# A change to a kernel

A Trainium2 kernel in raw Bass. Each change is traced through the code before it is run; then its result is given, and at the end why.

## The inputs

From the reference program:

~~~python
D_MODEL = 1024
BATCH = 1
SEQ = 512
DEPTH = 1
HEAD_DIM = 64
PLE_DIM = 256
RMS_EPS = 1e-6
DIL_HEADS = 8
DIL_PATTERNS = ((128, 1), (512, 4), (2048, 16))
DIL_BLOCK = 128
NSA_HEADS = 8
NSA_KV_HEADS = 2
CMP_BLOCK = 32
CMP_STRIDE = 16
CMP_HIDDEN = 256
SLC_BLOCK = 64
SLC_TOP_N = 16
SLC_FORCE = 1e9
WIN_SIZE = 512
WIN_BLOCK = 128
NSA_Q_CHUNK = 64
N_EXPERTS = 64
TOP_K = 8
N_GROUPS = 8
TOP_GROUPS = 4
EXPERT_HIDDEN = 256
SHARED_HIDDEN = 256
ROUTED_SCALE = 2.5
MOE_BLOCK = 256
A_WIDTH = DIL_HEADS * HEAD_DIM
B_WIDTH = NSA_HEADS * HEAD_DIM
KV_WIDTH = NSA_KV_HEADS * HEAD_DIM
IN_SIZES = (A_WIDTH, A_WIDTH, A_WIDTH, B_WIDTH, KV_WIDTH, KV_WIDTH, KV_WIDTH, KV_WIDTH, KV_WIDTH, KV_WIDTH, 3 * NSA_HEADS, D_MODEL, D_MODEL)
IN_COLS = sum(IN_SIZES)
kernel_name = "hybrid_dilated_nsa_moe_block"
~~~

The reference program's inputs, by name, type and shape:

~~~text
x: float32 [1, 512, 1024]
p: float32 [1, 1, 512, 256]
g_mix: float32 [1, 1024]
w_in: float32 [1, 1024, 4888]
cmp_pos_k: float32 [1, 32, 64]
cmp_w1_k: float32 [1, 2048, 256]
cmp_b1_k: float32 [1, 256]
cmp_w2_k: float32 [1, 256, 64]
cmp_pos_v: float32 [1, 32, 64]
cmp_w1_v: float32 [1, 2048, 256]
cmp_b1_v: float32 [1, 256]
cmp_w2_v: float32 [1, 256, 64]
w_branch_a: float32 [1, 512, 1024]
w_branch_b: float32 [1, 512, 1024]
w_out: float32 [1, 1024, 1024]
g_ffn: float32 [1, 1024]
w_router: float32 [1, 1024, 64]
router_bias: float32 [1, 64]
w_gate: float32 [1, 64, 1024, 256]
w_up: float32 [1, 64, 1024, 256]
w_down: float32 [1, 64, 256, 1024]
ws_gate: float32 [1, 1024, 256]
ws_up: float32 [1, 1024, 256]
ws_down: float32 [1, 256, 1024]
g_ple: float32 [1, 1024]
w_ple_gate: float32 [1, 1024, 1024]
w_ple: float32 [1, 256, 1024]
g_final: float32 [1024]
~~~

## The kernel

This version passes the check below. Parts that the changes do not touch are left out, as marked.

~~~python
from contextlib import ExitStack
import numpy as np
import concourse.bass as bass
from concourse import mybir
F32 = mybir.dt.float32
F32R = mybir.dt.float32r
I32 = mybir.dt.int32
BF16 = mybir.dt.bfloat16
ALU = mybir.AluOpType
ACT = mybir.ActivationFunctionType
AX_X = mybir.AxisListType.X
P = 128
S = 512
D = 1024
NT = S // P
KD = D // P
DH = 64
# ... lines 18 to 26 left out
COL_GB = COL_GA + D
# ... lines 28 to 43 left out
PASSES = ((0, 0), (0, 1), (1, 0))
# ... lines 45 to 51 left out
TWO_PARTS = ("q4", "q5", "q6", "q7")
# ... lines 53 to 56 left out
def layouts(inputs):
# ... lines 58 to 60 left out
    for name, c in PIECES:
        cols = list(range(c, c + DH)) + list(range(c + 4 * DH, c + 5 * DH)) if name in TWO_PARTS else slice(c, c + P)
        front.append(by_partitions(w_in[:, cols]))
    heads = wb.reshape(2, 4, DH, D).transpose(0, 2, 1, 3).reshape(P, 4, D)
    for m in range(KD):
        cols = slice(m * P, (m + 1) * P)
        front.append(np.concatenate([by_partitions(wa[:, cols]), heads[:, :, cols].reshape(P, -1)], axis=1))
# ... lines 68 to 121 left out
def build(nc, a, dbg=None):
# ... lines 123 to 125 left out
    xn2_d = nc.dram_tensor("xn2_rows", (S, D), F32, kind="Internal").ap()
    rows_d = nc.dram_tensor("expert_rows", (S * 8, D), F32, kind="Internal").ap()
    ctx = ExitStack()
    with ctx:
# ... lines 130 to 138 left out
        Y0 = H0 + NT * D
        G0 = Y0 + NT * D
# ... lines 141 to 149 left out
        h = sb("h", H0, [P, NT, D])
        y = sb("y", Y0, [P, NT, D])
# ... lines 152 to 160 left out
        bank = [ps(f"bank{i}", [P, 512]) for i in range(8)]
# ... lines 162 to 176 left out
        PIECE = {n: i for i, (n, _) in enumerate(pieces)}
# ... lines 178 to 182 left out
        for n, b_ in enumerate(buf_of):
# ... lines 184 to 186 left out
        for n, (name, _) in enumerate(pieces):
# ... lines 188 to 196 left out
        for n, (name, _) in enumerate(pieces):
# ... lines 198 to 221 left out
        def norm_sums(dve, t, src, junk, msum):
            return nc.vector.tensor_tensor_reduce(out=junk, in0=src, in1=src, scale=1.0 / D, scalar=EPS,
                                                  op0=ALU.mult, op1=ALU.add, accum_out=msum[:, t:t + 1])
# ... lines 225 to 244 left out
        F = {n: sem("f_" + n) for n in "done evicted scored biased exped scaled transposed copied values y_out".split()}
# ... lines 246 to 258 left out
        last_unit = {p_: max(i for i, u in enumerate(units) if u["pair"] == p_) for p_ in range(8)}
        first_unit = {p_: min(i for i, u in enumerate(units) if u["pair"] == p_) for p_ in range(8)}
# ... lines 261 to 274 left out
        for f, v in enumerate(products):
# ... lines 276 to 280 left out
        for f, v in enumerate(products):
# ... lines 282 to 369 left out
        def front_tensor(pe):
            def part(f, j):
# ... lines 372 to 375 left out
                if v[0] == "wide":
# ... lines 377 to 379 left out
                    for k in range(2 * j, 2 * j + 2):
                        for i, (zx, zw) in enumerate(PASSES):
                            last = nc.tensor.matmul(out[:, :], w6_hl[:, slot_at[n], zw, k, :], x_hl[:, zx, k, :],
                                                    start=k + i == 0, stop=k == KD - 1 and i == 2)
                elif v[0] == "rows":
# ... lines 385 to 388 left out
                    for k in range(4 * (j % 2), 4 * (j % 2) + 4):
                        for i, (zx, zw) in enumerate(PASSES):
                            last = nc.tensor.matmul(out[:, (t % 2) * 256:(t % 2) * 256 + 256], x_hl[:, zx, k, t * P:(t + 1) * P],
                                                    w6_hl[:, slot_at[n]:slot_at[n] + 2, zw, k, :], start=k + i == 0, stop=k == KD - 1 and i == 2)
                else:
                    if j == 0:
                        pe.wait_ge(s_hg, 2)
                    for k in range(2 * j, 2 * j + 2):
                        for i, (zx, zw) in enumerate(PASSES):
                            last = nc.tensor.matmul(out[0:24, :], gn_hl[:, zw, k, :], x_hl[:, zx, k, :], start=k + i == 0, stop=k == KD - 1 and i == 2)
                if j == 3:
                    last.then_inc(F["done"], 1)
            def scores(i):
# ... lines 402 to 407 left out
                for t in range(NT) if u["br"] == 0 else (u["qt"],):
                    for hh in range(2):
                        rows = slice(64 * hh, 64 * hh + 64)
# ... lines 411 to 446 left out
            for k, zx in [(0, 0), (1, 0), (0, 1), (1, 1)] + [(k, zx) for zx in range(2) for k in range(2, KD)]:
                pe.wait_ge((s_hi, s_lo)[zx], k + 1)
                if (k, zx) == (0, 0):
                    pe.wait_ge(s_split, 1)
                for zw in range(2 - zx):
                    last = nc.tensor.matmul(bank_of(0)[:, :], w6_hl[:, slot_at[0], zw, k, :], x_hl[:, zx, k, :],
                                            start=k + zx + zw == 0, stop=k == KD - 1 and zx == 1)
            last.then_inc(F["done"], 1)
            for f in range(1, N_FIRST):
                for j in range(4):
                    part(f, j)
# ... lines 458 to 486 left out
            for i in range(NU):
                if i + 2 < NU:
                    scores(i + 2)
                for v in in_slot[i]:
                    part(*v)
# ... lines 492 to 498 left out
        def front_vector(dve):
# ... lines 500 to 514 left out
            def compress_blocks(i):
# ... lines 516 to 518 left out
                for half in range(2):
                    for par in range(2):
                        for g in range(2):
                            src = slice(64 * g, 64 * g + 64)
# ... lines 523 to 569 left out
            def add_bias(i):
# ... lines 571 to 586 left out
                for hh in range(2):
                    nc.vector.tensor_tensor_reduce(out=sc[:, i % 3, hh, 0:n_of(u)], in0=bank[BS[hh]][:, 0:n_of(u)],
                                                   in1=bias[:, u["pair"] % 2, hh, S - n_of(u):S], scale=1.0, scalar=0.1 * BIG, op0=ALU.add, op1=ALU.min,
                                                   accum_out=minus_max[:, i % 4, hh:hh + 1]).then_inc(F["biased"], 1)
            def scale(i):
# ... lines 592 to 634 left out
            scale(0)
            for i in range(NU):
                if i + 2 < NU:
                    add_bias(i + 2)
                if i + 1 < NU:
                    scale(i + 1)
# ... lines 641 to 653 left out
        def front_scalar(act):
# ... lines 655 to 661 left out
            for k in range(KD):
                act.wait_ge(s_x_T[k // 2], 16)
                nc.scalar.activation(x_hl[:, 0, k, :], x_T[:, k, :], ACT.Copy, scale=g_col[:, k:k + 1]).then_inc(s_hi, 1)
# ... lines 665 to 669 left out
            for t in range(NT):
                act.wait_ge(s_rr, t + 1)
                last = nc.scalar.activation(diag[:, t, :], ident, ACT.Copy, scale=rr[:, t:t + 1])
# ... lines 673 to 679 left out
            nc.scalar.activation(gates, psv(BT[0], NT, 24), ACT.Sigmoid).then_inc(s_hg, 1)
# ... lines 681 to 686 left out
            def exps(i):
                u = units[i]
                if u["br"] == 0:
                    act.wait_ge(s_c, u["pair"] - 3)
                    for hh in range(2):
                        nc.scalar.activation(sc[:, i % 3, hh, 0:NT * NC], sc[:, i % 3, hh, 0:NT * NC], ACT.Exp, scale=-1.0).then_inc(F["exped"], 1)
                    return
                for hh in range(2):
                    act.wait_ge(F["biased"], 2 * i + hh + 1)
                    nc.scalar.activation(sc[:, i % 3, hh, 0:n_of(u)], sc[:, i % 3, hh, 0:n_of(u)], ACT.Exp, scale=-1.0,
                                         bias=minus_max[:, i % 4, hh:hh + 1], accum_out=rowsum[:, i % 4, hh:hh + 1]).then_inc(F["exped"], 1)
            def copies(i):
# ... lines 699 to 701 left out
                for hh in range(2):
                    act.wait_ge(F["transposed"], 2 * i + hh + 1)
                    rows, n = (slice(0, NC), S) if u["br"] == 0 else (slice(0, P), n_of(u))
# ... lines 705 to 741 left out
        trio = lambda a_, b_, c_: [[(v, row, 32, row) for row in (0, 32, 64)] + [(c_, 96, 32, 32 * i)] for i, v in enumerate((a_, b_))]
# ... lines 743 to 762 left out
        for s, u in enumerate(steps):
# ... lines 764 to 770 left out
        slot_of, landed_at, landed_gu, before, holder = {}, {}, {}, {}, {}
        for x, r in enumerate(load_order):
# ... lines 773 to 778 left out
        loads = sorted([(last_step[before[r]], 0, x, "gate_up") for x, r in enumerate(load_order) if r in before]
                       + [(last_step[before[r]] + 1, 1, x, "down") for x, r in enumerate(load_order) if r in before])
# ... lines 781 to 817 left out
        shT = [sb(f"shared_hT{t}", o, [P, 2, P]) for t, o in enumerate((G0 + 7168, place["mfull"][0], place["mfull"][0] + 256, N0))]
        wsd = [sb("w_shared_down0", K0 + (at_moe + 7) // 8 * 8, [P, D]), sb("w_shared_down1", place["dist"][0], [P, D])]
        assert at_moe + 8 + D <= WORK - 3072
# ... lines 821 to 829 left out
        raw = [sb(f"gate_up{b}", o, [P, 2, 2048])[:, :, :] for b, o in enumerate(gu_at)]
        Wd = [sb(f"down{b}", o, [P, 2, D])[:, :, :] for b, o in enumerate(down_at)]
        osb_t = sb("rows_out", G0 + 6144, [P, 2, D])
        osb = [osb_t[:, b, :] for b in range(2)]
        xgT = sb("xgT", K0 + WORK - 1024, [P, KD, CAP])[:, :, :]
        xg_t = sb("xg", X0 + 18432, [P, 2, D])
        xg = [xg_t[:, b, :] for b in range(2)]
        cn = ("gu_half sig merged_pe merged mt_hi mt_lo wo_done h_done ms rr xn stored xt_done xt_dve xt_act r_done listing_pe listing_act listing_dve listing_pool "
# ... lines 838 to 840 left out
        for engine, done in (("pe", "counts maskT_pe wnT_pe sorted sorted_too pos_pe before_pe offs_pe"), ("act", "sco maskT wnT part0 part1 part2"),
                             ("pool", "rest0 rest1"), ("dve", "mask wn cnt_sb perm perm32 smask order over_pe over")):
            for n, name in enumerate(done.split()):
# ... lines 844 to 857 left out
        def list_products(s, out):
            for r, row, n, _ in steps[s]:
                rows = slice(row, row + n)
# ... lines 861 to 876 left out
        def take_lists(dve, g, src):
            n, to = len(GROUPS[g]), slice(GROUPS[g][0], GROUPS[g][-1] + 1)
# ... lines 879 to 921 left out
        def middle_gpsimd(pool):
# ... lines 923 to 931 left out
            for c in range(2):
                pool.wait_ge(*LISTING["part%d" % c])
# ... lines 934 to 963 left out
        def middle_tensor(pe):
            pe.wait_ge(s_split, WM_PIECE + 1)
            for zx in range(2):
                for k in range(KD):
                    pe.wait_ge((s_yhi, s_ylo)[zx], k + 1)
                    for zw in range(2 - zx):
                        last = nc.tensor.matmul(bank[k // 4][:, :], w6_hl[:, SLOT_OF[0], zw, k, :], x_hl[:, zx, k, :],
                                                start=k % 4 + zx + zw == 0, stop=k % 4 == 3 and zx == 1)
            last.then_inc(M["merged_pe"], 1)
            for m in range(1, KD):
# ... lines 974 to 976 left out
                for i in range(2):
                    for k in range(4 * i, 4 * i + 4):
                        for j, (zx, zw) in enumerate(PASSES):
                            last = nc.tensor.matmul(bank[2 * (m % 4) + i][:, :], w6_hl[:, SLOT_OF[m], zw, k, :], x_hl[:, zx, k, :],
                                                    start=k % 4 + j == 0, stop=k % 4 == 3 and j == 2)
                last.then_inc(M["merged_pe"], 1)
            def out_proj(t, q, chunks_=range(KD)):
                lo = (2, 4, 0, 2)[q]
                for k in chunks_:
                    for i, (zx, zw) in enumerate(PASSES):
                        part_of_m = m_lo[:, k, t * P:(t + 1) * P] if zx else m_hi[:, t, k, :]
                        last = nc.tensor.matmul(bank[t][:, (q % 2) * 256:(q % 2 + 1) * 256], part_of_m,
                                                w6_hl[:, lo:lo + 2, zw, k, :], start=k + i == 0, stop=k == KD - 1 and i == 2)
# ... lines 990 to 1100 left out
        def middle_scalar(act):
# ... lines 1102 to 1104 left out
            def gate(m):
                nc.scalar.activation(gateT[:, m, :], gateT[:, m, :], ACT.Sigmoid)
                nc.scalar.activation(gateT[:, KD + m, :], gateT[:, KD + m, :], ACT.Sigmoid).then_inc(M["sig"], 1)
# ... lines 1108 to 1121 left out
            def turned_rows(t):
                act.wait_ge(M["xt_done"], t + 1)
                for k in range(4, KD):
                    last = nc.scalar.activation(xn2T[:, k, t * P:(t + 1) * P], psv(5, 4, P)[:, k - 4, :], ACT.Copy, scale=g2_col[:, k:k + 1])
# ... lines 1126 to 1132 left out
            for t in range(NT):
                if t == NT - 1:
                    act.wait_ge(M["r_done"], NT)
                last = nc.scalar.activation(sco[:, t, :], router_out(t), ACT.Sigmoid, scale=xpart[:, 4 + t:5 + t])
# ... lines 1137 to 1147 left out
            for t in range(NT):
                act.wait_ge(M["gu_done"], t + 1)
                nc.scalar.activation(shid[:, t, :], bank[t][:, 0:EH], ACT.Silu, scale=xpart[:, 4 + t:5 + t]).then_inc(M["silu"], 1)
            for t in range(2):
                shared_turned(act, t)
        def middle_vector(dve):
# ... lines 1154 to 1157 left out
            for m in range(KD):
                dve.wait_ge(M["sig"], m + 1)
# ... lines 1160 to 1295 left out
        def tables_before(dve, g):
            js = slice(16 * g, min(16 * g + 16, NOV))
# ... lines 1298 to 1323 left out
        emb = sb("emb", gu6[5], [P, NT, D])
        x3 = [sb(f"x3_{b}", o, [P, 2, KD, P], F32R) for b, o in enumerate((down6[5], gu6[0]))]
        sigt = [sb("sig_ple0", gu6[0] + 2048, [P, D]), sb("sig_ple1", place["mdil"][0], [P, D])]
        early = sb("ple_early", gu6[0], [P, 4, D])
# ... lines 1328 to 1330 left out
        junk = sb("squares", place["dist"][0], [P, D])[:, :]
        pTt = junk.rearrange("p (c n) -> p c n", c=2)
        wg_at = [gu6[2] + D * k for k in range(4)] + [down6[2] + D * k for k in range(2)] + [gu6[1] + D * k for k in range(2)]
        wg_in = [sb("w_gate_ple0", gu6[2], [P, 4, D]), sb("w_gate_ple4", down6[2], [P, 2, D]), sb("w_gate_ple6", gu6[1], [P, 2, D])]
        wg_raw = [wg_in[0][:, k, :] for k in range(4)] + [wg_in[1][:, k, :] for k in range(2)] + [wg_in[2][:, k, :] for k in range(2)]
        wg_lo = [sb(f"w_gate_lo{k}", o, [P, D], F32R)[:, :] for k, o in enumerate(wg_at)]
        hi_at = [gu6[3] + D * k for k in range(4)] + [down6[3] + D * k for k in range(2)] + [gu6[1] + D * (2 + k) for k in range(2)]
        wg_hi = [sb(f"w_gate_hi{k}", o, [P, D], F32R)[:, :] for k, o in enumerate(hi_at)]
        ring = [sb(f"rows{b}", o, [P, 4, D]) for b, o in enumerate((gu6[4], X0 + 16384, K0 + WORK - 4096, G0 + 4096))]
# ... lines 1340 to 1342 left out
        T = {n: sem("t_" + n) for n in "turned turned_sb w_hi w_lo mm emb took x_hi x_lo ss rr sig gated h3 ss2 rr2 out".split()}
# ... lines 1344 to 1347 left out
        part = small[:, 96:112]
        half_sums = small[:, 112:128]
        WG_ORDER = (6, 7, 0, 1, 2, 3, 4, 5)
        def rest_of_gate(n):
            k = WG_ORDER[n]
            nc.vector.wait_ge(T["w_hi"], n + 1)
            nc.vector.scalar_tensor_tensor(out=wg_lo[k], in0=wg_raw[k], scalar=gpk[:, k:k + 1], in1=wg_hi[k].bitcast(F32),
# ... lines 1355 to 1361 left out
        def gate_up_products(s):
            for k in range(KD):
                for r, row, n, _ in steps[s]:
                    rows = slice(row, row + n)
# ... lines 1366 to 1380 left out
        def step_down_products(s):
            for i in range(2):
                for c in range(2):
                    for r, row, n, _ in steps[s]:
                        rows = slice(row, row + n)
# ... lines 1386 to 1388 left out
        def experts_sync(sp):
# ... lines 1390 to 1439 left out
            x_of = {x: last_step[r] for x, r in enumerate(load_order)}
# ... lines 1441 to 1514 left out
        def experts_vector(dve):
# ... lines 1516 to 1524 left out
            for s in range(NS):
                if s == 1:
                    take_lists(dve, 1, bank[BL][:, 4 * LIST:8 * LIST])
                for n in [n for part in lists_in(s) for n in part]:
# ... lines 1529 to 1548 left out
        def experts_scalar(act):
# ... lines 1550 to 1552 left out
            def rows_out(s):
# ... lines 1554 to 1556 left out
                nc.scalar.activation(osb[s % 2][:, 512:1024], bank[BO[1]][:, :], ACT.Copy, scale=wts[:, s:s + 1]).then_inc(E["o_act"], 1)
            def round_gate(k):
                act.wait_ge(s_wg[2 if k >= 6 else k // 4], 16)
                nc.scalar.activation(wg_hi[k], wg_raw[k], ACT.Copy, scale=gpk[:, k:k + 1]).then_inc(T["w_hi"], 1)
# ... lines 1561 to 1614 left out
                    pool.indirect_dma_start(out=xg[0], out_offset=None, in_=xn2_d,
                                            in_offset=bass.IndirectOffsetOnAxis(ap=idx_v, axis=0),
                                            bounds_check=S - 1, oob_is_err=False).then_inc(V["xg"], 16)
                    pool.wait_ge(V["dve"], 6 * j + O_ACT)
                    pool.sem_inc(s_tick2, 1)
                    pool.indirect_dma_start(out=rows_d, out_offset=bass.IndirectOffsetOnAxis(ap=dst_v, axis=0),
                                            in_=osb[0], in_offset=None, bounds_check=8 * S - 1, oob_is_err=False).then_inc(V["stored"], 16)
                    pool.wait_ge(V["stored"], 16 * j + 16)
        def overflow_tensor(pe):
            pe.wait_ge(M["tables"], 2)
            more = pe.value_load(ntot[0:1, 0:1], min_val=0, max_val=NOV)
            with pe.If(more > 0):
                pe.wait_ge(E["o_dve"], NS)
                pe.wait_ge(E["o_act"], NS)
                pe.wait_ge(E["idx"], len(GROUPS))
                pe.wait_ge(T["turned_sb"], 2)
                with pe.Fori(0, more) as j:
                    r = pe.value_load(etab[0:1, bass.ds(j, 1)], min_val=0, max_val=NE - 1)
                    pe.wait_ge(V["dve"], 6 * j + OH)
                    for t in range(NT):
                        last = nc.tensor.matmul(bank[BL][:, 0:LIST], onehot[:, t, :], tokw[:, :, t, bass.ds(r, 1)], start=t == 0, stop=t == NT - 1)
                    last.then_inc(V["pe"], 1)
                    pe.wait_ge(V["xg"], 16 * j + 16)
                    gathered_transposes(0, xg[0], V)
                    gathered_transposes(1, xg[0], V)
                    pe.wait_ge(V["dve"], 6 * j + XT_IN)
                    pe.wait_ge(V["gate_up"], 16 * j + 16)
                    for k in range(KD):
                        last = nc.tensor.matmul(bank[BH][:, :], xgT[:, k, :], wgu[:, k, :, :], start=k == 0, stop=k == KD - 1)
                    last.then_inc(V["pe"], 1)
                    pe.wait_ge(V["dve"], 6 * j + HID)
                    hidden_transposes(V)
                    pe.wait_ge(V["dve"], 6 * j + HT_IN)
                    pe.wait_ge(V["down"], 16 * j + 16)
                    down_products(Wd[last6[4]], V)
                    pe.wait_ge(V["dve"], 6 * j + O_ACT)
        def overflow_vector(dve):
            dve.wait_ge(M["tables"], 2)
            more = dve.value_load(ntot[0:1, 0:1], min_val=0, max_val=NOV)
            with dve.If(more > 0):
                dve.wait_ge(E["list"], NS)
                for b in range(2):
                    dve.wait_ge(stored[b], 16 * ((NS + 1 - b) // 2))
                with dve.Fori(0, more) as j:
                    r = dve.value_load(etab[0:1, bass.ds(j, 1)], min_val=0, max_val=NE - 1)
                    nc.vector.tensor_scalar(slotq, C["slot"], q128[:, bass.ds(j, 1)], None, ALU.add)
                    dve.drain()
                    nc.vector.tensor_tensor(onehot, slotq.unsqueeze(1).to_broadcast([P, NT, CAP]),
                                            posm[:, r, :].unsqueeze(2).to_broadcast([P, NT, CAP]), ALU.is_equal).then_inc(V["dve"], 1)
                    dve.wait_ge(V["pe"], 6 * j + LISTED)
                    dve.sem_inc(s_tick5, 1)
                    nc.vector.tensor_copy(listed1, bank[BL][:, 0:LIST])
                    dve.drain()
                    nc.vector.scalar_tensor_tensor(out=place1[:, 0:1], in0=listed1[:, 0:1], scalar=float(S), in1=listed1[:, 1:2], op0=ALU.add, op1=ALU.add)
                    nc.vector.tensor_tensor(place1[:, 1:2], listed1[:, 3:4], listed1[:, 4:5], ALU.add)
                    dve.drain()
                    nc.vector.tensor_copy(idx_v, place1[:, 0:1]).then_inc(V["dve"], 1)
                    nc.vector.scalar_tensor_tensor(out=dst_v, in0=place1[:, 0:1], scalar=8.0, in1=listed1[:, 2:3], op0=ALU.mult, op1=ALU.add)
                    nc.vector.tensor_tensor(w_v, place1[:, 1:2], listed1[:, 5:6], ALU.add)
                    dve.wait_ge(V["pe"], 6 * j + XT_OUT)
                    for half in range(2):
                        last = nc.vector.tensor_copy(xgT[:, 4 * half:4 * half + 4, :], psv(BX[half], 4, P))
                    last.then_inc(V["dve"], 1)
                    dve.wait_ge(V["silu"], j + 1)
                    nc.vector.tensor_tensor(hid, hid, bank[BH][:, EH:2 * EH], ALU.mult).then_inc(V["dve"], 1)
                    dve.wait_ge(V["pe"], 6 * j + HT_OUT)
                    nc.vector.tensor_copy(hT, psv(BT2, 2, P)).then_inc(V["dve"], 1)
                    dve.wait_ge(V["pe"], 6 * j + DN)
                    for half in range(2):
                        last = nc.vector.tensor_scalar(osb[0][:, 512 * half:512 * half + 512], bank[BO[half]][:, :], w_v, None, ALU.mult)
                    last.then_inc(V["dve"], 1)
                    dve.wait_ge(V["stored"], 16 * j + 16)
        def overflow_scalar(act):
            act.wait_ge(M["tables"], 2)
            more = act.value_load(ntot[0:1, 0:1], min_val=0, max_val=NOV)
            with act.If(more > 0):
                act.wait_ge(E["hT_pe"], NS)
                with act.Fori(0, more) as j:
                    act.wait_ge(V["pe"], 6 * j + GU)
                    nc.scalar.activation(hid, bank[BH][:, 0:EH], ACT.Silu).then_inc(V["silu"], 1)
# ... lines 1695 to 1700 stand in the diff
            sp.wait_ge(E["dn"], NS)
            for n in range(2 * NT):
                t, half = n // 2, n % 2
                mine = rows_d[t * 8 * P:(t + 1) * 8 * P, :].rearrange("(p j) n -> p j n", j=8)
                if t == 0:
                    for q in (2 * half, 2 * half + 1):
                        o = 2 * (q % 2)
                        if q == 0:
                            sp.dma_start(ring[0][:, 0, :], mine[:, 0, :]).then_inc(s_first, 16)
                            sp.dma_start(ring[0][:, 1, :], mine[:, 1, :]).then_inc(s_quarter[0], 16)
                        else:
                            sp.dma_start(ring[half][:, o:o + 2, :], mine[:, 2 * q:2 * q + 2, :]).then_inc(s_quarter[q], 16)
                else:
                    if n >= 4:
                        sp.wait_ge(T["took"], n - 3)
                    sp.dma_start(ring[n % 4][:, :, :], mine[:, 4 * half:4 * half + 4, :]).then_inc(s_rows[n % 4], 16)
            for t in range(NT - 1):
                sp.wait_ge(T["out"], t + 1)
                sp.dma_start(a["out"][0, t * P:(t + 1) * P, :], h[:, t, :]).then_inc(s_out, 16)
            for half in range(2):
                sp.wait_ge(T["out"], NT + half)
                cols = slice(512 * half, 512 * half + 512)
                sp.dma_start(a["out"][0, (NT - 1) * P:NT * P, cols], h[:, NT - 1, cols]).then_inc(s_out, 16)
            sp.wait_ge(s_out, 16 * (NT + 1))
        def tail_gpsimd(pool):
            def root(t, o, name):
                pool.wait_ge(T["ss" + name], 2 * t + 1)
                nc.gpsimd.tensor_scalar(part[:, o + t:o + t + 1], half_sums[:, o + 2 * t:o + 2 * t + 1], EPS, None, ALU.add)
                pool.drain()
# ... lines 1730 to 1735 stand in the diff
            for t in range(NT):
                root(t, 8, "2")
        def tail_tensor(pe):
            pe.wait_ge(T["turned_sb"], 2)
            pe.wait_ge(E["o_dve"], NS)
            pe.wait_ge(E["o_act"], NS)
            pe.wait_ge(s_p, 32)
            for t in range(NT):
                for i in range(2):
                    if t >= 2:
                        pe.wait_ge(s_quarter[2 * (t - 2) + i], 16)
                    for c in range(2):
                        last = nc.tensor.matmul(bank[BE[t][i]][:, :], pTt[:, c, t * P:(t + 1) * P], wpl[c][:, i * 512:(i + 1) * 512],
                                                start=c == 0, stop=c == 1)
                    last.then_inc(T["mm"], 1)
            def turn_tile(t):
                pe.wait_ge(T["took"], 2 * t + 2)
                if t < 2:
                    pe.wait_ge(T["emb"], 2 + 4 * t)
                for half in range(2):
                    for k in range(4):
                        c = (4 * half + k) * P
                        last = nc.tensor.transpose(bank[BX3[t % 2][half]][:, k * P:(k + 1) * P], h[:, t, c:c + P], ident)
                    last.then_inc(T["turned"], 1)
            def gate_part(t, i, js):
                if js[0] == 0 and t < 2:
                    pe.wait_ge(T["emb"], 4 + 4 * t)
                elif js[0] == 0:
                    pe.wait_ge(T["sig"], 2 * (t - 2) + i + 1)
                for k in js:
                    if i == 0 and k % 4 == 0:
                        pe.wait_ge(T["x_lo"], 2 * t + k // 4 + 1)
                    for n, (zx, zw) in enumerate(PASSES):
                        last = nc.tensor.matmul(bank[BG[t % 2][i]][:, :], x3[t % 2][:, zx, k, :], (wg_hi, wg_lo)[zw][k][:, i * 512:(i + 1) * 512],
# ... lines 1770 to 1783 stand in the diff
                    act.wait_ge(T["mm"], 2 * t + i + 1)
                    nc.scalar.copy(emb[:, t, i * 512:(i + 1) * 512], bank[BE[t][i]][:, :]).then_inc(T["emb"], 1)
            nc.scalar.activation(half_sums[:, 15:16], half_sums[:, 14:15], ACT.Sigmoid)
            def halves(t):
                if t >= 2:
                    act.wait_ge(T["mm"], 8 + 2 * (t - 1))
                for half in range(2):
                    act.wait_ge(T["turned"], 1 + 2 * t + half + 1)
                    nc.scalar.copy(x3[t % 2][:, 0, 4 * half:4 * half + 4, :], psv(BX3[t % 2][half], 4, P)).then_inc(T["x_hi"], 1)
            def squares(t, name, o, halves_of=(0, 1)):
                for half in halves_of:
                    if o:
                        act.wait_ge(T["h3"], 2 * t + half + 1)
                    act.drain()
                    nc.scalar.activation(junk[:, 0:512], h[:, t, 512 * half:512 * half + 512], ACT.Square, scale=D ** -0.5,
                                         accum_out=half_sums[:, o + 2 * t + half:o + 2 * t + half + 1]).then_inc(T[name], 1)
            def sigmoids(t, halves_of=(0, 1)):
                act.wait_ge(T["rr"], t + 1)
                for i in halves_of:
                    act.wait_ge(T["mm"], 8 + 2 * t + i + 1)
# ... lines 1804 to 1809 stand in the diff
            squares(1, "ss", 0)
            sigmoids(0)
            halves(2)
            squares(2, "ss", 0)
            sigmoids(1)
            halves(3)
            squares(3, "ss", 0)
            sigmoids(2)
            squares(0, "ss2", 8)
# ... lines 1819 to 1826 stand in the diff
                    dve.wait_ge(s_first, 16)
                    nc.vector.tensor_tensor(h[:, 0, :], h[:, 0, :], ring[0][:, 0, :], ALU.add)
                    dve.drain()
                    dve.wait_ge(s_quarter[0], 16)
                    nc.vector.tensor_tensor(h[:, 0, :], h[:, 0, :], ring[0][:, 1, :], ALU.add)
                    dve.drain()
                    for q in range(1, 4):
                        r = ring[q // 2][:, 2 * (q % 2):2 * (q % 2) + 2, :]
                        dve.wait_ge(s_quarter[q], 16)
                        nc.vector.tensor_tensor(r[:, 0, :], r[:, 0, :], r[:, 1, :], ALU.add)
                        dve.drain()
                        last = nc.vector.tensor_tensor(h[:, 0, :], h[:, 0, :], r[:, 0, :], ALU.add)
                        if q % 2:
                            last.then_inc(T["took"], 1)
                        dve.drain()
                    return
                for n in (2 * t, 2 * t + 1):
                    r = ring[n % 4]
                    dve.wait_ge(s_rows[n % 4], 16 if n < 6 else 32)
                    nc.vector.tensor_tensor(r[:, 0:2, :], r[:, 0:2, :], r[:, 2:4, :], ALU.add)
                    dve.drain()
                    nc.vector.tensor_tensor(r[:, 0, :], r[:, 0, :], r[:, 1, :], ALU.add)
                    dve.drain()
                    nc.vector.tensor_tensor(h[:, t, :], h[:, t, :], r[:, 0, :], ALU.add).then_inc(T["took"], 1)
                    dve.drain()
            def rests(t):
                for half in range(2):
                    dve.wait_ge(T["x_hi"], 2 * t + half + 1)
                    ks = slice(4 * half, 4 * half + 4)
                    nc.vector.tensor_tensor(x3[t % 2][:, 1, ks, :], psv(BX3[t % 2][half], 4, P), x3[t % 2][:, 0, ks, :].bitcast(F32), ALU.subtract).then_inc(T["x_lo"], 1)
            def gated(t, halves_of=(0, 1)):
                for i in halves_of:
                    cols = slice(i * 512, (i + 1) * 512)
                    dve.wait_ge(T["sig"], 2 * t + i + 1)
# ... lines 1861 to 1866 stand in the diff
                    nc.vector.scalar_tensor_tensor(out=h[:, t, cols], in0=h[:, t, cols], scalar=part[:, 12 + t:13 + t], in1=gfin[:, cols],
                                                   op0=ALU.mult, op1=ALU.mult).then_inc(T["out"], 1)
            for n in range(2, KD):
                rest_of_gate(n)
            dve.wait_ge(s_gp, 16)
            for t in range(NT):
                add_rows(t)
                rests(t)
            gated(0)
            gated(1)
            gated(2)
# ... lines 1878 to 1884 stand in the diff
            @block.sync
            def _(sp):
                front_sync(sp)
                middle_sync(sp)
                experts_sync(sp)
                overflow_sync(sp)
                tail_sync(sp)
            @block.gpsimd
            def _(pool):
                front_gpsimd(pool)
                middle_gpsimd(pool)
                experts_gpsimd(pool)
                overflow_gpsimd(pool)
                tail_gpsimd(pool)
            @block.tensor
            def _(pe):
                front_tensor(pe)
                middle_tensor(pe)
                experts_tensor(pe)
                overflow_tensor(pe)
                tail_tensor(pe)
            @block.vector
            def _(dve):
                front_vector(dve)
                middle_vector(dve)
                experts_vector(dve)
                overflow_vector(dve)
                tail_vector(dve)
            @block.scalar
            def _(act):
                front_scalar(act)
                middle_scalar(act)
                experts_scalar(act)
                overflow_scalar(act)
                tail_scalar(act)
def dump(nc, s, dst, src):
    with nc.Block() as block:
        @block.sync
        def _(sp):
            sp.dma_start(dst, src).then_inc(s, 16)
            sp.wait_ge(s, 16)
_INS = ["x", "p", "g_ffn", "w_router", "router_bias", "w_down", "ws_down", "g_ple", "w_ple_gate", "w_ple", "g_final"]
_LAID_OUT = ["x", "g_mix", "w_in", "cmp_pos_k", "cmp_w1_k", "cmp_b1_k", "cmp_w2_k", "cmp_pos_v", "cmp_w1_v", "cmp_b1_v", "cmp_w2_v", "w_branch_a", "w_branch_b", "w_out"]
def kernel(**inputs):
    import concourse.bacc as bacc
    from concourse.bass_utils import run_bass_kernel_spmd
    nc = bacc.Bacc("TRN2", target_bir_lowering=False, num_devices=1)
    arrays = {"in_" + n: np.ascontiguousarray(inputs[n]) for n in _INS}
    arrays["in_cst"] = constants()[0]
    arrays["in_g_ffn_col"] = np.ascontiguousarray(np.asarray(inputs["g_ffn"])[0].reshape(KD, P).T)
    arrays.update({"in_" + n: np.ascontiguousarray(v) for n, v in layouts(inputs).items()})
    arrays["in_ws_gate_up"] = np.stack([np.asarray(inputs[n])[0].reshape(KD, P, EH).transpose(1, 0, 2) for n in ("ws_gate", "ws_up")], axis=2).reshape(P, -1)
    arrays["in_w_gate_up"] = np.stack([np.asarray(inputs[n]).reshape(NE, P, KD, EH) for n in ("w_gate", "w_up")], axis=3).reshape(NE, P, -1)
    a = {n[3:]: nc.dram_tensor(n, v.shape, mybir.dt.from_np(v.dtype), kind="ExternalInput").ap() for n, v in arrays.items()}
    a["out"] = nc.dram_tensor("out_0", (1, S, D), F32, kind="ExternalOutput").ap()
    build(nc, a)
    r = run_bass_kernel_spmd(nc, [arrays], core_ids=[0])
    return r.results[0]["out_0"]
~~~

## The check

Each version is built for the chip and then run in the instruction-level simulator with its race detector on. The run must end, and the outputs must be finite and agree with the reference within bounds. A version can fail by a data race, a semaphore race, a deadlock, NaN or inf, wrong values, a read of memory that it has not written, or a refusal by the build. The simulator fills memory that was never written with NaN and refuses most reads of bytes that still belong to an earlier tile.

## Change 1, to the kernel above

~~~diff
--- before.py
+++ after.py
@@ -1695,6 +1695,7 @@
                     act.wait_ge(V["dve"], 6 * j + HID)
         BX3, BG = ((0, 7), (1, 2)), ((3, 4), (5, 6))
         BE = ((0, 7), (3, 4), (1, 2), (5, 6))
+        BQ = (6, 0)
         def tail_sync(sp):
             for b in range(2):
                 sp.wait_ge(stored[b], 16 * ((NS + 1 - b) // 2))
@@ -1730,6 +1731,10 @@
                 pool.wait_ge(T["ss" + name], 2 * t + 2)
                 nc.gpsimd.tensor_tensor(part[:, o + t:o + t + 1], part[:, o + t:o + t + 1], half_sums[:, o + 2 * t + 1:o + 2 * t + 2], ALU.add)
                 pool.drain()
+                if name and t == NT - 1:
+                    pool.wait_ge(T["ss2"], 2 * t + 3)
+                    nc.gpsimd.tensor_tensor(part[:, o + t:o + t + 1], part[:, o + t:o + t + 1], half_sums[:, 0:1], ALU.add)
+                    pool.drain()
                 nc.gpsimd.tensor_tensor(part[:, o + 4 + t:o + 5 + t], part[:, o + t:o + t + 1], C["nhalf"][:, 0:1], ALU.pow).then_inc(T["rr" + name], 1)
             for t in range(NT):
                 root(t, 0, "")
@@ -1770,14 +1775,24 @@
                                                 start=k + n == 0, stop=k == KD - 1 and n == 2)
                 if js[-1] == KD - 1:
                     last.then_inc(T["mm"], 1)
+            def last_quarter(q):
+                if q == 0:
+                    pe.wait_ge(T["sig"], 2 * (NT - 3) + 2)
+                for k in range(KD):
+                    for n, (zx, zw) in enumerate(PASSES):
+                        last = nc.tensor.matmul(bank[BQ[q]][:, 0:256], x3[1][:, zx, k, :], (wg_hi, wg_lo)[zw][k][:, 512 + 256 * q:768 + 256 * q],
+                                                start=k + n == 0, stop=k == KD - 1 and n == 2)
+                last.then_inc(T["mm"], 1)
             turn_tile(0)
             pe.wait_ge(T["w_lo"], KD)
-            for t in range(NT):
+            for t in range(NT - 1):
                 gate_part(t, 0, range(KD))
                 gate_part(t, 1, range(4))
-                if t + 1 < NT:
-                    turn_tile(t + 1)
+                turn_tile(t + 1)
                 gate_part(t, 1, range(4, KD))
+            gate_part(NT - 1, 0, range(KD))
+            for q in range(2):
+                last_quarter(q)
         def tail_scalar(act):
             for t in range(NT):
                 for i in range(2):
@@ -1804,6 +1819,16 @@
                     if t >= 2:
                         act.wait_ge(T["gated"], 2 * (t - 2) + i + 1)
                     nc.scalar.activation(sigt[t % 2][:, i * 512:(i + 1) * 512], bank[BG[t % 2][i]][:, :], ACT.Sigmoid, scale=part[:, 4 + t:5 + t]).then_inc(T["sig"], 1)
+            def last_sigmoid(q):
+                act.wait_ge(T["mm"], 8 + 2 * (NT - 1) + 2 + q)
+                act.wait_ge(T["gated"], 2 * (NT - 3) + 2)
+                nc.scalar.activation(sigt[1][:, 512 + 256 * q:768 + 256 * q], bank[BQ[q]][:, 0:256], ACT.Sigmoid,
+                                     scale=part[:, 3 + NT:4 + NT]).then_inc(T["sig"], 1)
+            def last_squares(q, o):
+                act.wait_ge(T["h3"], 2 * (NT - 1) + 2 + q)
+                act.drain()
+                nc.scalar.activation(junk[:, 0:256], h[:, NT - 1, 512 + 256 * q:768 + 256 * q], ACT.Square, scale=D ** -0.5,
+                                     accum_out=half_sums[:, o:o + 1]).then_inc(T["ss2"], 1)
             halves(0)
             squares(0, "ss", 0)
             halves(1)
@@ -1819,8 +1844,11 @@
             squares(1, "ss2", 8)
             sigmoids(3, (0,))
             squares(2, "ss2", 8)
-            sigmoids(3, (1,))
-            squares(3, "ss2", 8)
+            last_sigmoid(0)
+            squares(3, "ss2", 8, (0,))
+            last_sigmoid(1)
+            last_squares(0, 15)
+            last_squares(1, 0)
         def tail_vector(dve):
             def add_rows(t):
                 if t == 0:
@@ -1861,6 +1889,12 @@
                     nc.vector.tensor_tensor(emb[:, t, cols], emb[:, t, cols], sigt[t % 2][:, cols], ALU.mult).then_inc(T["gated"], 1)
                     dve.drain()
                     nc.vector.tensor_tensor(h[:, t, cols], h[:, t, cols], emb[:, t, cols], ALU.add).then_inc(T["h3"], 1)
+            def last_gated(q):
+                cols = slice(512 + 256 * q, 768 + 256 * q)
+                dve.wait_ge(T["sig"], 2 * (NT - 1) + 2 + q)
+                nc.vector.tensor_tensor(emb[:, NT - 1, cols], emb[:, NT - 1, cols], sigt[1][:, cols], ALU.mult).then_inc(T["gated"], 1)
+                dve.drain()
+                nc.vector.tensor_tensor(h[:, NT - 1, cols], h[:, NT - 1, cols], emb[:, NT - 1, cols], ALU.add).then_inc(T["h3"], 1)
             def finish(t):
                 dve.wait_ge(T["rr2"], t + 1)
                 for cols in (slice(0, D),) if t < NT - 1 else (slice(0, 512), slice(512, D)):
@@ -1878,7 +1912,8 @@
             finish(0)
             gated(3, (0,))
             finish(1)
-            gated(3, (1,))
+            last_gated(0)
+            last_gated(1)
             finish(2)
             finish(3)
         with nc.Block() as block:
~~~

### Trace

1. The hunks, in order.
 - `BQ = (6, 0)`: a new pair of PSUM banks.
 - `root`: for name "2" and t = 3, a third wait (`ss2` at 2t+3), an add of `half_sums[:, 0:1]` and a drain.
 - `tail_tensor`: `last_quarter(q)` writes 256 columns of banks 6 and 0 and increments `mm`. The t loop runs 0 to 2, then `gate_part(3, 0, ...)`, then two quarters.
 - `tail_scalar`: `last_sigmoid` touches `sigt[1]`, `mm`, `gated` and `sig`. `last_squares` touches `junk`, `half_sums` and `ss2`. The closing sequence changes.
 - `tail_vector`: `last_gated` touches `emb`, `h`, `sig`, `gated` and `h3`, and replaces `gated(3, (1,))`.

2. The `mm` counts. The embedding products give 8. Tiles 0, 1 and 2 give two each, reaching 14. `gate_part(3, 0, range(KD))` gives 15, `last_quarter(0)` 16 and `last_quarter(1)` 17. `sigmoids(3, (0,))` waits 8+6+0+1 = 15. `last_sigmoid(q)` waits `8 + 2 * (NT - 1) + 2 + q` = 16 and 17. `halves(3)` waits 12, the end of tile 1. All increments come from TensorE, whose matmuls complete in program order by the Trainium skill's tensor engine page, so each value names one product group.

3. Was a transpose dropped with the shortened loop? Trips t = 0, 1, 2 call `turn_tile(1)`, `turn_tile(2)` and `turn_tile(3)`. With `turn_tile(0)` before the loop, all four tiles are turned, between the same products as before. The removed branch only skipped the call at t = 3.

4. Bank 6 in `last_quarter(0)`. `BG[1]` is (5, 6), so its last user is tile 1, second half. That product is read by `sigmoids(1)` with i = 1, whose increment takes `sig` to 4. The new wait is `2 * (NT - 3) + 2` = 4. The removed `gate_part(3, 1, ...)` would have waited 2*(3-2)+1+1 = 4, the same value. The embedding product in bank 6 (`BE[3][1]`) was copied out by ScalarE ahead of those sigmoids. That bank is free.

5. Bank 0 in `last_quarter(1)` carries no wait of its own. Who touched it last? It is `BX3[0][0]`, written by `turn_tile(2)`, then read by `halves(2)` on ScalarE and `rests(2)` on VectorE. `rests(2)` waits `x_hi` at 5 before its own read, so the ScalarE read of bank 0 is behind it. `rests(2)` raises `x_lo` to 5 and 6, and `rests(3)` to 7 and 8. `gate_part(3, 0, ...)` waits `x_lo` at 2*3+0+1 = 7 for k = 0 and 8 for k = 4. TensorE has therefore seen both readers finished before `last_quarter(1)`. Tile 3 turns through banks 1 and 2, and nothing later uses bank 0 but `last_sigmoid(1)`, which waits for 17. No bank conflict arises: while bank 0 is written, ScalarE reads bank 5 or bank 6.

6. Operands and accumulation of the quarters. `x3[1][:, zx, k, :]` holds tile 3, complete at `x_lo` 8. The weight slices are 512:768 and 768:1024 of `[P, D]` tiles, all split before `pe.wait_ge(T["w_lo"], KD)`. Output is 256 fp32, half a bank. `start=k + n == 0` is true on the first of 24 products and `stop` on the last. The first product clears the bank's bits, and the two groups sit in different banks, so neither clears the other's.

7. Sigmoids. `sig` reaches 6 after tiles 0 to 2, 7 at `sigmoids(3, (0,))`, then 8 and 9. `last_gated(q)` waits 8+q. `sigt[1][:, 512:1024]` was last read by `gated(1)`, i = 1, which takes `gated` to 4. `last_sigmoid` waits 4. The slices 512:768 and 768:1024 are disjoint. The scale is `part[:, 3 + NT:4 + NT]`, column 7, which is 4+t for t = 3. ScalarE already waited `rr` at 4 in `sigmoids(3, (0,))`.

8. Gating. `last_gated` multiplies `emb`, drains, then adds into `h`. `h3` goes 6, 7, 8, 9. `squares(3, "ss2", 8, (0,))` waits 7, and `last_squares(q)` waits `2 * (NT - 1) + 2 + q` = 8 and 9. While `last_squares(0, 15)` reads h columns 512:768, VectorE may be adding into 768:1024, a separate range.

9. Column 0 of `half_sums` is reused by `last_squares(1, 0)`. Could GpSimd still be reading the earlier value? `squares(0, "ss", 0)` wrote it and `root(0, 0, "")` reads it in its first instruction. That is followed by `pool.drain()` and finally `pow` with the `rr` increment. ScalarE waits `rr` at least at 1 in `sigmoids(0)`, long before the end. The read is finished.

10. Does the old content of column 0 leak into the new sum? If `accum_out` added to its destination, column 0 would carry tile 0's sum. Column 15 in the passing kernel already receives the warm-up `Sigmoid` and then a square sum, and `rowsum[:, i % 4, ...]` is refilled every four units directly by the exponentials shown. Those results would be wrong if the destination were added in, so it is overwritten. `act.drain()` separates the new write from earlier ones, and covers `junk[:, 0:256]` too.

11. Counts on `ss2`: six for tiles 0 to 2, then 7 (column 14), 8 (column 15), 9 (column 0). `root(3, 8, "2")` waits 7 and reads column 14, waits 8 and reads 15, waits 9 and reads 0. Drains separate the read-modify-writes of `part[:, 11:12]`. `EPS` is added once and each square carries `D ** -0.5`, so the three pieces form the same mean. The branch is false for name "".

12. Is there a cycle? `finish(0)` needs `ss2` 2 and `finish(1)` needs 4, both issued by ScalarE before `sigmoids(3, (0,))` or depending only on `h3` up to 4. `last_sigmoid(0)` follows `squares(2)`, which needs `h3` 6 from `gated(2)`. `squares(3, half 0)` needs `h3` 7, from `gated(3, (0,))`, ahead of `finish(1)`. `last_sigmoid(1)` needs only `mm` 17 and `gated` 4. Then `last_gated(1)` gives `h3` 9, ScalarE gives `ss2` 9, GpSimd gives `rr2` 4, and `finish(3)` runs. TensorE's new wait is `sig` 4. No engine waits on something behind itself.

13. `finish(3)` rewrites all of `h[:, 3, :]`. Its `rr2` wait at 4 lies behind `ss2` 9, hence behind every square read and, through `h3` 9, the last VectorE add. `T["out"]` still ends at 5 and the stores' waits fit.

14. Nothing found breaks. The riskiest new access is the write of bank 0 without a wait of its own, and `pe.wait_ge(T["x_lo"], 2 * t + k // 4 + 1)` in `gate_part(3, 0, ...)` closes it. Next is column 0, closed by the `rr` waits. The forecast is a pass.

Verdict before the run: it passes the check (chance of passing: 93 in 100).

### Result

The version passed the check.

## Why change 1 passed

A near version failed with a data race:

~~~text
PsumBankConflict: PSUM bank conflict (core 0): Activation READ(bank6) and the earlier PE WRITE(bank6) both use PSUM bank 6, partitions 0-31, and nothing orders them: the earlier instruction is PE instruction #5606 and engine Activation is only synchronized with PE instructions through #5586.
Prior Instruction I-9356 :  PE Matmult out=[dt.float32@bank6_set+256:[[512, 128], [1, 256]]] in=[dt.float32r@sb_w_gate_lo6_103_set+768:[[1024, 128], [1, 256]], dt.float32r@sb_x3_1_89_set+768:[[2048, 128], [1, 128]]] start_tensor_calc=False stop_tensor_calc=False tile_size=(128, 128) tile_position=(0, 0) 
[cut]
~~~

From that version to this one:

~~~diff
--- before.py
+++ after.py
@@ -1696,4 +1696,5 @@
         BX3, BG = ((0, 7), (1, 2)), ((3, 4), (5, 6))
         BE = ((0, 7), (3, 4), (1, 2), (5, 6))
+        BQ = (6, 0)
         def tail_sync(sp):
             for b in range(2):
@@ -1776,10 +1777,9 @@
                     last.then_inc(T["mm"], 1)
             def last_quarter(q):
-                cols = slice(256 * q, 256 * q + 256)
                 if q == 0:
                     pe.wait_ge(T["sig"], 2 * (NT - 3) + 2)
                 for k in range(KD):
                     for n, (zx, zw) in enumerate(PASSES):
-                        last = nc.tensor.matmul(bank[BG[1][1]][:, cols], x3[1][:, zx, k, :], (wg_hi, wg_lo)[zw][k][:, 512 + 256 * q:768 + 256 * q],
+                        last = nc.tensor.matmul(bank[BQ[q]][:, 0:256], x3[1][:, zx, k, :], (wg_hi, wg_lo)[zw][k][:, 512 + 256 * q:768 + 256 * q],
                                                 start=k + n == 0, stop=k == KD - 1 and n == 2)
                 last.then_inc(T["mm"], 1)
@@ -1823,5 +1823,5 @@
                 act.wait_ge(T["mm"], 8 + 2 * (NT - 1) + 2 + q)
                 act.wait_ge(T["gated"], 2 * (NT - 3) + 2)
-                nc.scalar.activation(sigt[1][:, 512 + 256 * q:768 + 256 * q], bank[BG[1][1]][:, 256 * q:256 * q + 256], ACT.Sigmoid,
+                nc.scalar.activation(sigt[1][:, 512 + 256 * q:768 + 256 * q], bank[BQ[q]][:, 0:256], ACT.Sigmoid,
                                      scale=part[:, 3 + NT:4 + NT]).then_inc(T["sig"], 1)
             def last_squares(q, o):
~~~

The easiest place to break was the split itself. ScalarE reads the first 256 results of the last half while TensorE may still be writing the next 256. `last_sigmoid(0)` waits `mm` 16, which covers `last_quarter(0)` only.

In the near version both quarters sat in `bank[BG[1][1]]`, bank 6, at `256 * q`. Its message shows a matmul of the second quarter (`bank6_set+256`, weights at `+768`) against an Activation read of bank 6, with nothing ordering them. Disjoint columns do not help. By message and Trainium skill (PSUM page) alike, two engines must be ordered per bank and 32-partition quadrant.

`BQ = (6, 0)`, used in both the matmul and the activation, puts the overlapping write in bank 0.

Bank 0 is free by then. `rests(2)` waits `x_hi` 5 before reading it, so ScalarE's copy is done, and raises `x_lo` to 5 and 6. `gate_part(3, 0, ...)` waits `x_lo` 7 and 8 before `last_quarter(1)` is issued. Bank 6 is guarded by the wait for `sig` 4, and the bank 0 read waits for `mm` 17. A run on a chip: not run.

The trace in hindsight. The forecast was right. Step 5 decided it: bank 0 has no wait of its own, and `x_lo` 7 and 8 in `gate_part(3, 0, ...)` order both earlier readers before the write. It also noted that ScalarE reads bank 5 or 6 meanwhile, the overlap on which the near version failed. Recounted: `mm` 15, 16, 17; `sig` 7, 8, 9; `h3` 7, 8, 9; `ss2` 7, 8, 9; `out` 5. One remark in step 5 is too narrow: `last_quarter(1)` waits only for `sig` 4 and `x_lo` 8, so ScalarE may still be in `sigmoids(2)`, reading bank 3 or 4, while bank 0 is written. Those banks differ from bank 0 too, so the conclusion stands. Step 10 inferred from other uses in the kernel that `accum_out` overwrites its destination; the pass supports this for the simulator only. Step 6 leaned on left-out lines for the `w_lo` increment that ends `rest_of_gate`, and step 10 assumed that no left-out line clears `rowsum`.

To carry over. When a PSUM result is split so that one engine reads the first part while TensorE writes the next, check that the parts lie in different banks, since disjoint columns of one bank still conflict. Then find the wait that shows the new bank's previous readers have finished.
